# A change to a kernel

A Trainium2 kernel in raw Bass. Each change is traced through the code before it is run; then its result is given, and at the end why.

## The inputs

From the reference program:

~~~python
D_MODEL = 1024
BATCH = 1
SEQ = 512
DEPTH = 2
N_MIXERS = 2
RMS_EPS = 1e-6
L2_EPS = 1e-6
GDN_HEADS = 8
GDN_DK = 128
GDN_DV = 128
GDN_CONV = 4
GDN_CHUNK = 64
GDN_QK_WIDTH = GDN_HEADS * GDN_DK
GDN_V_WIDTH = GDN_HEADS * GDN_DV
GDN_IN_WIDTH = 2 * GDN_QK_WIDTH + 2 * GDN_V_WIDTH + 2 * GDN_HEADS
DIL_GROUPS = ((128, 1), (512, 4), (2048, 16))
N_DIL_GROUPS = 3
DIL_HEADS_PER_GROUP = 8
DIL_HEAD_DIM = 64
DIL_TOTAL_HEADS = N_DIL_GROUPS * DIL_HEADS_PER_GROUP
DIL_IN_WIDTH = 3 * DIL_TOTAL_HEADS * DIL_HEAD_DIM
DIL_OUT_WIDTH = DIL_HEADS_PER_GROUP * DIL_HEAD_DIM
ALIBI_MAX_BIAS = 8.0
FFN_HIDDEN = -(-8 * D_MODEL // (3 * 256)) * 256
GRID_W = 64
CTX_LEN = 256
HEAD_DIM = 64
NA_HEADS = 6
NA_WIN_R = 8
NA_WIN_C = 16
SG_GROUPS = 4
SG_CHUNK = 128
GQA_Q_HEADS = 6
GQA_KV_HEADS = 2
Q_BLOCK = 128
ROPE_THETA = 10000.0
D_A = NA_HEADS * HEAD_DIM
D_B = SG_GROUPS * HEAD_DIM
D_C = GQA_Q_HEADS * HEAD_DIM
D_MIX = D_A + D_B + D_C
D_KV_C = GQA_KV_HEADS * HEAD_DIM
N_MOD = 6
def setup_inputs(seed=0):
    out = dict(first_inputs(seed))
    for name, value in second_inputs(seed + 1).items():
        if name != "x":
            out[name + "_2"] = value
    return out
def setup_inputs(seed=0):
    import zlib
    import numpy as np
    out = dict(_drawn_inputs(seed))
    spreads = {}
    factors = {'norm_mix': 4.924,
     'norm_ffn': 4.906,
     'gdn_norm_w': 8.0,
     'dil_q_norm': 8.0,
     'dil_k_norm': 8.0,
     'b_mod_2': 3.411,
     'rpb_2': 40.598,
     'b_s_2': 31.312,
     'g_sgu_2': 31.084,
     'g_q_2': 8.0,
     'g_k_2': 8.0,
     'g_out_2': 8.0}
    for name, (base, spread) in spreads.items():
        noise = np.random.default_rng([zlib.crc32(name.encode()), seed]).standard_normal(out[name].shape)
        drawn = base * np.exp(spread * noise) if base else spread * noise
        out[name] = jnp.asarray(drawn.astype(out[name].dtype))
    for name, factor in factors.items():
        out[name] = (out[name] * factor).astype(out[name].dtype)
    return out
~~~

## The kernel

This version passes the check below. Parts that the changes do not touch are left out, as marked.

~~~python
from contextlib import ExitStack
from functools import partial
import numpy as np
import concourse.bass as bass
from concourse import mybir
F32 = mybir.dt.float32
F32R = mybir.dt.float32r
ALU = mybir.AluOpType
ACT = mybir.ActivationFunctionType
AX = mybir.AxisListType.X
M, A_, SUB = ALU.mult, ALU.add, ALU.subtract
S, LC, D = 512, 256, 1024
# ... lines 13 to 19 left out
C_NMIX, C_NFFN, C_GNW, C_CONV, C_DQ, C_DK, C_ALOG, C_DT = 0, 16, 32, 33, 129, 130, 131, 132
C_C, C_BMOD, C_GQ, C_GK, C_GOUT, C_LN, C_BS = 133, 149, 245, 247, 249, 265, 329
NCOL = 337
K_ID, K_ONE, K_BONE, K_EPS, K_SEL, K_SUM, K_RES = 0, 128, 256, 384, 389, 391, 398
# ... lines 24 to 30 left out
def constants():
# ... lines 32 to 60 left out
    for query, key in ((0, 0), (16, 8), (48, 32)):
        c, cc = query + i % 16, key + np.arange(256)[None, :] % 32
# ... lines 63 to 89 left out
    def at(self, *name):
        if self.counting and name not in self.stands:
            return None, 0
        return self.stands[name]
# ... lines 94 to 96 left out
    def done(self, *name):
        self.n += 16
        self.book.stands[name] = (self.sem, self.n)
        return self.sem, 16
# ... lines 101 to 107 left out
    def done(self, *name):
        self.n += 1
        self.book.note(name, self.sem, self.n)
        return self.sem, 1
    def mark(self, *name):
        self.book.note(name, self.sem, self.n)
    def wait_ge(self, sem, n):
        if n and self.seen.get(id(sem), 0) < n:
            self.seen[id(sem)] = n
            self.e.wait_ge(sem, n)
# ... lines 118 to 133 left out
        before, self.held[s] = self.held[s], name
        self.slot[name] = s
        return self.tiles[s], before
    def of(self, *name):
        return self.tiles[self.slot.get(name, 0)]
class Piece:
    def __init__(self, tag, n, load, col, kt, width, streams, final, evac, tok=False, fourth=False):
        self.tag, self.n, self.load, self.col, self.kt, self.width = tag, n, load, col, kt, width
# ... lines 142 to 156 left out
        self.key, self.hi, self.lo, self.n = key, hi, lo, n
# ... lines 158 to 205 left out
    def __init__(self, tag, streams, ready, scale, shift, gain=None, key=None, h=None, hi=None, lo=None):
        self.tag, self.streams, self.ready, self.scale, self.shift = tag, streams, ready, scale, shift
        self.gain, self.key, self.h, self.hi, self.lo = gain, key, h, hi, lo
# ... lines 209 to 212 left out
def build(nc, a, out):
    ctx = ExitStack()
    with ctx:
        def sb(name, shape):
            return ctx.enter_context(nc.sbuf_tensor(name, shape, F32))
        def sem(name):
            return ctx.enter_context(nc.semaphore(name))
# ... lines 220 to 225 left out
        X = sb("X", [128, 8, S])
        KC = sb("KC", [128, K_RES])
# ... lines 228 to 237 left out
        H = U[:, 0:4096].rearrange("p (a b) -> p a b", a=8)
# ... lines 239 to 244 left out
        e1, e64, ea2, one1, e128 = (KC[:, K_EPS + n:K_EPS + n + 1] for n in range(5))
        def col(n):
            return COL[:, n:n + 1]
# ... lines 248 to 257 left out
        at = book.at
# ... lines 259 to 266 left out
        PS = Ring(banks)
# ... lines 268 to 276 left out
        def bank(*name):
            ps, before = PS.take(*name)
            if before:
                pe.wait_ge(*at("ps", *before))
            return ps
# ... lines 282 to 293 left out
        def tp(outs):
            for o, i in outs:
                k = i.shape[0]
                x = pe.e.transpose(o, i, ident[0:k, 0:k])
            return x
        def activate(o, i, fn, **kw):
            if fn in (ACT.Exp, ACT.Ln) and act.table != "log":
                act.e.preload_act_table_set("natural_log_exp_and_others")
                act.table = "log"
            elif fn in (ACT.Silu, ACT.Gelu_apprx_tanh, ACT.Sigmoid):
                act.table = "other"
            return act.e.activation(o, i, fn, **kw)
        def act_square(src, n, *name):
# ... lines 307 to 309 left out
            activate(q[:, 0:n], src, ACT.Square).then_inc(*act.done("square", *name))
# ... lines 311 to 320 left out
        def act_rstd(n, scale, eps, *name):
            rr, before = RR.take(*name)
            act.wait_ge(*at("sum", *name))
            if before:
                act.wait_ge(*at("rr read", *before))
            activate(rr[:, 0:n], PS.of(*name)[:, 0:n], ACT.Ln, scale=scale, bias=eps).then_inc(*act.done("ps", *name))
            act.wait_ge(*at("ps", *name))
            activate(rr[:, 0:n], rr[:, 0:n], ACT.Exp, scale=-0.5).then_inc(*act.done("rstd", *name))
        def act_parts(key, hi, src, ks, ready):
            for k in ks:
                act.wait_ge(*at(*ready, k))
                activate(hi[:, k, :], src[:, k, :], ACT.Copy).then_inc(*act.done("x hi", key, k))
# ... lines 333 to 336 left out
        def dve_part(key, hi, lo, src, k):
            dve.wait_ge(*at("x hi", key, k))
            dve.e.tensor_tensor(lo[:, k, :], src[:, k, :], hi[:, k, :], SUB).then_inc(*dve.done("x lo", key, k))
        def dve_parts(key, hi, lo, src, kt):
            for k in range(kt):
                dve_part(key, hi, lo, src, k)
        def dve_rms_parts(tag, w, key, hi, lo, src):
            dve.wait_ge(*at("rstd", tag))
            for k in range(9):
                if k < 8:
                    dve.e.scalar_tensor_tensor(src[:, k, :], X[:, k, :], col(w + k), RR.of(tag)[:, 0:S], M, M).then_inc(
# ... lines 348 to 355 left out
        def columns(tag, c0, c1, kt, streams, evac):
            out_ = []
            for c in range(c0, c1, 512):
                w = min(512, c1 - c)
                out_ += [Piece(tag, (c - c0) // 128 + j, (tag, (c - c0) // 512), j, kt, 128, streams,
                               j == w // 128 - 1, evac) for j in range(w // 128)]
            return out_
# ... lines 363 to 383 left out
        def pe_products(pieces, wh, lead=1, between={}):
            for p in pieces:
                WH_OF[p.tag] = wh
            head = pieces[:lead]
            last = [s for s, x in enumerate(head[0].streams) if x][0]
            for what, p, n, s in steps(pieces, lead):
                if what == "evac":
                    if p.evac.pe:
                        p.evac.pe(n, s, PS.of(*product_name(p, n, s)), product_name(p, n, s))
                    continue
                if what == "split":
                    continue
                if p.tok:
                    pe_token_products(p, view(wh_of(p)[:, 0:int(np.prod(p.shape()))], p.shape()),
                                      p.pick(ring_lo[WSLOT.of(p.load)]))
                    pe_read(p)
                    continue
                early = lead > 1 and p in head
                group = [p] if not early else head if p is head[-1] else []
                for g in group:
                    bank(*product_name(g, g.n, s))
                    if early:
                        PS.keep(*product_name(g, g.n, s))
                    pe.wait_ge(*at("w lo", g.tag, g.n))
                for k in range(p.kt):
                    for g in group:
                        t = pe_tile(g, s, PS.of(*product_name(g, g.n, s)), k)
                        if k == p.kt - 1:
# ... lines 412 to 417 stand in the diff
                    if s == (last if early else g.ends_on()):
                        pe_read(g)
        def pe_read(p):
            pe.mark("wh read", p.tag, p.n)
            if p.final:
                pe.mark("ring read", p.load)
        def pe_token_products(p, hi, lo):
# ... lines 425 to 445 left out
        def act_split(p, wh):
            t, before = wh.take(p.tag, p.n)
            hi = view(t[:, 0:int(np.prod(p.shape()))], p.shape())
            act.wait_ge(*at("filled", p.load))
            if before:
                act.wait_ge(*at("wh read", *before))
            activate(hi, p.pick(ring[WSLOT.of(p.load)]), ACT.Copy).then_inc(*act.done("w hi", p.tag, p.n))
        def dve_split(p, wh):
            i = WSLOT.of(p.load)
            hi = view(wh.of(p.tag, p.n)[:, 0:int(np.prod(p.shape()))], p.shape())
            dve.wait_ge(*at("w hi", p.tag, p.n))
            dve.e.tensor_tensor(p.pick(ring_lo[i]), p.pick(ring[i]), hi, SUB).then_inc(*dve.done("w lo", p.tag, p.n))
        def act_products(pieces, wh, ahead=0, lead=1, taken=(), behind={}):
            for what, p, n, s in steps(pieces, lead):
                if what == "split" and p not in pieces[:ahead]:
                    act_split(p, wh)
                    if pieces.index(p) in behind:
                        behind[pieces.index(p)]()
                elif what == "evac" and p.evac.act and (p.tag, n, s) not in taken:
                    p.evac.act(n, s, PS.of(*product_name(p, n, s)), product_name(p, n, s))
        def dve_products(pieces, wh, ahead=0, lead=1):
            for what, p, n, s in steps(pieces, lead):
                if what == "split" and p not in pieces[:ahead]:
                    dve_split(p, wh)
                elif what == "evac" and p.evac.dve:
                    p.evac.dve(n, s, PS.of(*product_name(p, n, s)), product_name(p, n, s))
# ... lines 472 to 479 left out
            dve.e.tensor_tensor(X[:, n, :], X[:, n, :], ps, A_).then_inc(*dve.done("ps", *name))
# ... lines 481 to 527 left out
        def act_ffn_w_in(tag, c, ps=(0, 1)):
            for p in ps:
# ... lines 530 to 532 left out
                activate(WI[p][0], ffn_in_half(tag, c, p, ring), ACT.Copy).then_inc(*act.done("wi hi", tag, c, p))
        def dve_ffn_w_in(tag, c, ps=(0, 1), final=True):
            for p in ps:
                dve.wait_ge(*at("wi hi", tag, c, p))
                dve.e.tensor_tensor(WI[p][1], ffn_in_half(tag, c, p, ring), WI[p][0], SUB).then_inc(
# ... lines 538 to 540 left out
        def act_ffn_w_out(tag, c):
            act.wait_ge(*at("filled", (tag, "out", c // 2)))
            if c == 10:
                act.wait_ge(*at("gate up", tag, 10))
            elif c:
                act.wait_ge(*at("down", tag, c - 1))
            activate(WO(c)[0], ffn_out_half(tag, c, ring), ACT.Copy).then_inc(*act.done("wo hi", tag, c))
        def dve_ffn_w_out(tag, c):
            dve.wait_ge(*at("wo hi", tag, c))
            dve.e.tensor_tensor(WO(c)[1], ffn_out_half(tag, c, ring), WO(c)[0], SUB).then_inc(*dve.done("wo lo", tag, c))
# ... lines 551 to 557 left out
        def pe_ffn(tag, ns, then=None, mid={}, between={}, last=None):
# ... lines 559 to 639 left out
        def dve_ffn_gate(tag, ns, c, j, s):
# ... lines 641 to 646 left out
            dve.e.tensor_tensor(g[:, 0:n], SQ.of("gate", *name)[:, 0:n], PS.of("ffn", *name, 1)[:, 0:n], M).then_inc(
# ... lines 648 to 651 left out
            dve.e.tensor_tensor(lo, g[:, 0:n], hi, SUB).then_inc(*dve.done("tg read", *name))
# ... lines 653 to 659 left out
        def act_ffn(tag, ns, then=None, early=None, mid={}, taken=(), inner={}, outer={}):
# ... lines 661 to 685 left out
        def dve_ffn(tag, ns, take_out, then=None, early=None, mid={}, taken=(), last=None, inner={}):
# ... lines 687 to 723 left out
        def act_ffn1(tag, before, then=None, early=None, mid={}):
# ... lines 725 to 729 left out
        def pool_ffn1(tag, before, mid={}):
# ... lines 731 to 734 left out
        def pe_ffn1(tag, then=None, mid={}, last=None):
            pe_ffn(tag, [S], then, mid, {}, last)
        def dve_ffn1(tag, before, l, then=None, early=None, mid={}, last=None):
# ... lines 738 to 802 left out
        def dve_norm_weights(N, P):
            J = N.J
            if N.gain is not None:
                dve.wait_ge(*at("norm sums", N.tag))
                dve.e.reduce_sum(P.g5s, P.g5, AX).then_inc(*dve.done("norm sum", N.tag))
            dve.wait_ge(*at("norm weights", N.tag))
            for s in N.streams:
                dve.e.tensor_tensor(P.cbr[s][:, :, 2 * J:3 * J], P.cb[s][:, :, 0:J], P.cbr[s][:, :, 0:J], SUB).then_inc(
                    *dve.done("norm column", N.tag, s))
        def pe_norm_columns(N, P):
# ... lines 813 to 818 left out
            if N.gain is not None:
                ps = bank("consts", N.tag)
                pe.wait_ge(*at("norm sum", N.tag))
                pe.e.matmul(ps[:, 0:5], ones, P.g5s, start=True, stop=True).then_inc(*pe.done("consts", N.tag))
        def act_norm_columns(N, P):
            J = N.J
            for s in N.streams:
                for i in range(2):
                    act.wait_ge(*at("columns", N.tag, s, i))
                    activate(P.ct[s][0:3 * J, 512 * i:512 * i + 512], PS.of("columns", N.tag, s, i)[0:3 * J, :],
                             ACT.Copy).then_inc(*act.done("ps", "columns", N.tag, s, i))
        def dve_norm_consts(N):
# ... lines 831 to 838 left out
            dve.e.tensor_tensor(CS[:, 7:8], CS[:, 4:5], CS[:, 6:7], SUB).then_inc(*dve.done("consts there", N.tag))
# ... lines 840 to 858 left out
        def act_sums(N, s):
# ... lines 860 to 864 left out
            activate(rr[:, 0:n], PS.of("stat", N.tag, s)[:, 0:n], ACT.Copy).then_inc(*act.done("ps", "stat", N.tag, s))
# ... lines 866 to 876 left out
        def norm_rows(eng, N, s, part):
# ... lines 878 to 887 left out
            def parts(i, j):
# ... lines 889 to 891 left out
                eng.e.tensor_tensor(RWR[s][:, :, j:2 * j], v, RWR[s][:, :, 0:j], SUB).then_inc(
# ... lines 893 to 1063 left out
        def pe_attention(tag, steps_, side, ready):
            for nm in ready:
                pe.wait_ge(*at(*nm))
            for n in range(len(steps_) + 3):
# ... lines 1068 to 1089 left out
                if n >= 3:
                    m = n - 3
                    ps = bank(tag, m, "value")
                    for e, job in enumerate(steps_[m]):
                        vals = job[1]
# ... lines 1095 to 1180 left out
        def sp_mod(l, c):
            fill_cols(("mod", l, c), a["w_mod"][l][:, c * 512:(c + 1) * 512], 8, 512)
# ... lines 1183 to 1225 left out
        GC, BT, EG, KB, GL, TL, CD = (arena(o_ + 32 * n, 4, 8) for n in range(7))
# ... lines 1227 to 1307 left out
        def pe_gates_turned():
            ps, pb = bank("gates turned"), bank("beta turned")
# ... lines 1310 to 1316 left out
        def dve_gates_turned():
            ps, pb = PS.of("gates turned"), PS.of("beta turned")
# ... lines 1319 to 1343 left out
        def qkv_pieces(hg):
            out_ = []
# ... lines 1346 to 1407 left out
        def pe_heads(hg, i):
# ... lines 1409 to 1412 left out
            if 5 <= i <= 8:
# ... lines 1414 to 1417 left out
                pg, pb = bank("g row", hg, h), bank("beta row", hg, h)
# ... lines 1419 to 1641 left out
        def act_gdn(hg):
# ... lines 1643 to 1650 left out
            for c in range(4):
                act.wait_ge(*at("k turned", hg, c))
                for h in range(4):
                    activate(hs4(kbe[:, c, :], h), hs4(PS.of("k turned", hg, c), h), ACT.Copy,
                             scale=KB[:, c, h0 + h:h0 + h + 1]).then_inc(*act.done("k beta decayed", hg, c, h))
# ... lines 1656 to 1768 left out
        QD, KD, VD = arena(0, 12, 512), arena(6144, 12, 512), arena(12288, 4, 1536)
# ... lines 1770 to 1803 left out
        def dil_pieces():
            out_ = columns("dil q", 0, 1536, 8, [h_dil], head_norm(QD, col(C_DQ), 1.0, e64))
# ... lines 1806 to 1918 left out
                dve.e.tensor_copy(ROWS_[0:8, :], ps[0:8, :]).then_inc(*dve.done("ps", "dil meet", z, 0))
# ... lines 1920 to 1923 left out
                dve.e.tensor_copy(SB_[z], p2).then_inc(*dve.done("ps", "dil meet", z, 1))
# ... lines 1925 to 1941 left out
                dve.e.tensor_copy(ROWS_[0:4, :], ps[0:4, :]).then_inc(*dve.done("ps", "dil meet", z, 2))
# ... lines 1943 to 1947 left out
        def act_dil_meet(z):
            act.wait_ge(*at("dil d", z, 1))
            activate(SC_[z], SC_[z], ACT.Exp).then_inc(*act.done("dil e", z))
# ... lines 1951 to 2011 left out
        def act_dil_bias(h):
            act.wait_ge(*at("di"))
            for g, (o0, o1) in enumerate(((0, 256), (256, 384), (384, 512))):
                slope = float(2.0 ** (-8.0 * (g * 8 + h + 1) / 24))
                activate(BI[h % 4][:, o0:o1], DI[:, o0:o1], ACT.Copy, scale=slope).then_inc(
# ... lines 2017 to 2070 left out
        def act_dil_out():
            for p in dil_out_pieces()[0:2]:
                act_split(p, WHDO)
            for j in range(4):
                act.wait_ge(*at("dil o", j))
                activate(f_hi[:, j, :], PS.of("dil o", j), ACT.Copy).then_inc(*act.done("x hi", "o dil", j))
            act_products(dil_out_pieces(), WHDO, 2, 2)
        def dve_dil_out():
            for p in dil_out_pieces()[0:2]:
                dve_split(p, WHDO)
            for j in range(4):
                dve.wait_ge(*at("x hi", "o dil", j))
                dve.e.tensor_tensor(f_lo[:, j, :], PS.of("dil o", j), f_hi[:, j, :], SUB).then_inc(
# ... lines 2084 to 2086 left out
        XC = view(U[:, UN - 2048:UN], (8, LC))
        HC = view(U[:, UN - 4096:UN - 2048], (8, LC))
# ... lines 2089 to 2095 left out
        QA, QAX, KA, KAX = take(3, S), take(3, LC), take(3, S), take(3, LC)
        VA, VAX = take(4, 384), take(2, 384)
        ZB, ZBX = take(4, 512), take(2, 512)
        QC, QCX, KCx, KCX = take(3, S), take(3, LC), take(1, S), take(1, LC)
        VC, VCX = take(4, 128), take(2, 128)
# ... lines 2101 to 2112 left out
        STS, SG, SCR = take(6, 24), take(24), take(384)
        assert spare + 4096 + 2048 + 3072 <= 4096 + AMAX
        MASK, CO, SI, RM = NM[:, 0:768], NM[:, 768:1280], NM[:, 1280:1792], NM[:, 1792:1920]
        HP = [[view(ru(o, 8 * n), (8, n)) for o in (hi, lo)]
              for hi, lo, n in ((spare, 0, S), (spare + 4096, UN - 4096, LC))]
        XS, HS, NS2 = [X, XC], [H, HC], [S, LC]
        OT = H[:, :, :].rearrange("p a b -> p (a b)").rearrange("p (a b) -> p a b", a=4)
        OTX = HC.rearrange("p a b -> p (a b)").rearrange("p (a b) -> p a b", a=2)
        OTS = [OT, OTX]
        MGv = [part_views(4096, 20480, 8, S), part_views(8192, 10240, 8, LC)]
        WHM, WHO = [wh_ring(spare + 6144, i) for i in ((0, 1, 2), (2, 1, 0))], [wh_ring(24576) for _ in range(2)]
# ... lines 2124 to 2138 left out
        def gated(l, g, ready, N, then={}):
            def on_dve(n, s, ps, name):
# ... lines 2141 to 2143 left out
                dve.e.scalar_tensor_tensor(x, ps[:, 0:NS2[s]], MODS[l][:, 8 * g + n, s:s + 1], x, M, A_).then_inc(
# ... lines 2145 to 2152 left out
        def streams(l):
            out_ = [Stream((("ln mix", l), s), rows_of(HP[s][0], 8), rows_of(HP[s][1], 8), NS2[s]) for s in range(2)]
            return out_, (out_ if l == 0 else out_[:1])
        def store(dsts, scale=1.0):
            def on_act(n, s, ps, name):
                act.wait_ge(*at(*name))
                activate(dsts[s][:, n, :], ps[:, 0:dsts[s].shape[2]], ACT.Copy, scale=scale).then_inc(
                    *act.done("ps", *name))
            return Evac(act=on_act)
        def store_queries(n, s, ps, name):
# ... lines 2163 to 2165 left out
            activate(QA[:, n, :].rearrange("p (j r c) -> p j r c", j=4, r=8),
                     ps.rearrange("p (r j c) -> p j r c", r=8, j=4), ACT.Copy, scale=0.125).then_inc(
# ... lines 2168 to 2174 left out
        def turned(l):
# ... lines 2176 to 2188 left out
            def on_dve(n, s, ps, name):
                dst, w = place(n, s), NS2[s]
                rr = RR.of("head", name)[:, 0:w]
                dve.wait_ge(*at("rstd", "head", name))
                dve.e.scalar_tensor_tensor(dst, ps[:, 0:w], col((C_GQ if n < 3 else C_GK) + l), rr, M, M).then_inc(
# ... lines 2194 to 2204 left out
        def in_pieces(l):
            both, qs = streams(l)
            out_ = columns(("ka", l), 0, 384, 8, both, store((KA, KAX)))
# ... lines 2208 to 2241 left out
        def act_ctx_mid():
            N = N_IN[0]
            def load():
                act.wait_ge(*at("end", "dil out", "pe"))
                act.e.dma_start(XC, a["ctx"]).then_inc(*lane("xc").done("xc in"))
            def squares():
                act_norm_columns(N, P_FFN)
                act.wait_ge(*at("xc in"))
                for k in range(8):
                    activate(HC[:, k, :], XC[:, k, :], ACT.Square).then_inc(*act.done("square", N.tag, 1, k))
# ... lines 2252 to 2359 left out
        def act_in(l):
# ... lines 2361 to 2394 left out
            act_products(in_pieces(l), WHM[l], 3, 3, taken, {4 + k: partial(act_y, N, 0, k) for k in range(8 * l)})
            act.mark("end", ("in", l), "act")
        def dve_in(l):
# ... lines 2398 to 2403 left out
            dve_products(in_pieces(l), WHM[l], 3, 3)
# ... lines 2405 to 2417 left out
        def mix_outs(l):
            return [(0, t) for t in range(4)] + ([(1, t) for t in range(2)] if l == 0 else [])
# ... lines 2420 to 2422 left out
        def sp_values(l):
            for t in range(4):
                sp.wait_ge(*at("ps", "product", ("va", l), t, 0))
            if l:
                sp.wait_ge(*at("end", ("mix", 0), "pe"))
            for j in range(4):
                for r in range(8):
                    p0 = 64 * (r % 2) + KEY_COLUMN[j]
                    sp.e.dma_start(VW[32 * (r % 4):32 * (r % 4) + 32, 2 * j + r // 4, :],
                                   VA[p0:p0 + 32, r // 2, :]).then_inc(*lane("vw").done("vw", l))
# ... lines 2433 to 2438 stand in the diff
                for j in range(4):
                    jobs = []
                    for e, h in enumerate((2 * a, 2 * a + 1)):
                        pb, hv = slice(64 * e, 64 * e + 64), slice(h * 64, (h + 1) * 64)
                        qv = QA[pb, a, 128 * j:128 * j + 128]
                        kv = columns_of(KA[pb, a, :], KEY_COLUMN[j], 32)
                        jobs.append(([([(qv, kv, 0), (qv, KAX[pb, a, :], 256)], 512, local_bias(h, j))],
                                     [VW[:, 2 * j + i, hv] for i in range(2)] + [VAX[:, i, hv] for i in range(2)],
                                     OT[:, j, hv], ("bias", "mix", l, h)))
                    out_.append(jobs)
                if l == 0:
                    for t in range(2):
                        jobs = []
                        for e, h in enumerate((2 * a, 2 * a + 1)):
                            pb, hv = slice(64 * e, 64 * e + 64), slice(h * 64, (h + 1) * 64)
                            jobs.append(([([(QAX[pb, a, t * 128:(t + 1) * 128], KAX[pb, a, :], 0)], 256, None)],
# ... lines 2455 to 2476 stand in the diff
        def pool_bias(l):
            pool.e.memset(EZ, 0.0).then_inc(*pool.done("bias zero", l))
            for h in range(6):
                pool.wait_ge(*at("rpb", l, h))
                pool.wait_ge(*at("nm", l))
                pool.e.tensor_tensor(EB[h % 4], EB[h % 4], MASK, A_).then_inc(*pool.done("bias", "mix", l, h))
        def gate_tiles(l, i):
            s, t = mix_outs(l)[i]
            zb = (ZB, ZBX)[s]
            return STS[:, i, :], zb[:, t, 0:256], zb[:, t, 256:512], OTS[s][:, t, 384:640]
        def dve_gating(l, i, part):
# ... lines 2488 to 2492 left out
            elif part == 1:
                dve.wait_ge(*at("gate rstd", l, i))
                dve.e.tensor_scalar(vv, vv, st[:, 16:17], st[:, 18:19], SUB, M).then_inc(*dve.done("gate norm", l, i))
                dve.wait_ge(*at("gate norm", l, i))
                dve.wait_ge(*at("gs", l))
                dve.e.tensor_tensor(vv, vv, GS, M).then_inc(*dve.done("gate v", l, i))
            else:
                dve.wait_ge(*at("gate mix", l, i))
                for g in range(4):
                    dve.e.scalar_tensor_tensor(o[:, g * 64:(g + 1) * 64],
                                               PS.of("gate mix", l, i)[:, g * 64:(g + 1) * 64],
                                               col(C_BS + 4 * l + g), u[:, g * 64:(g + 1) * 64], A_, M).then_inc(
                        *dve.done("gate out", l, i, g))
                dve.mark("ps", "gate mix", l, i)
        def act_gating(l, i, part):
            st, u, vv, o = gate_tiles(l, i)
            if part == 0:
                act.wait_ge(*at("bn all", l, i))
                activate(st[:, 18:19], st[:, 17:18], ACT.Ln, bias=e1).then_inc(*act.done("gate ln", l, i))
                act.wait_ge(*at("gate ln", l, i))
                activate(st[:, 18:19], st[:, 18:19], ACT.Exp, scale=-0.5).then_inc(*act.done("gate rstd", l, i))
        def pe_gating(l, i, part):
            st, u, vv, o = gate_tiles(l, i)
            if part == 2:
                ps = bank("gate mix", l, i)
                pe.wait_ge(*at("gate v", l, i))
                pe.wait_ge(*at("ws", l))
                for g in range(4):
# ... lines 2521 to 2527 stand in the diff
            cc = SG[:, c0:c0 + len(outs)]
            act.wait_ge(*ready)
            for n, (s, t) in enumerate(outs):
                if n:
                    act.wait_ge(*at("group sum", l, i, n - 1))
                activate(SCR[:, 0:hi - lo], OTS[s][:, t, lo:hi], ACT.Square, accum_out=cc[:, n:n + 1]).then_inc(
                    *act.done("group sum", l, i, n))
            act.wait_ge(*at("group sum", l, i, len(outs) - 1))
            activate(cc, cc, ACT.Ln, scale=1.0 / (hi - lo), bias=e1).then_inc(*act.done("group ln", l, i))
            act.wait_ge(*at("group ln", l, i))
            activate(cc, cc, ACT.Exp, scale=-0.5).then_inc(*act.done("group rstd", l, i))
        def dve_group(l, i):
            lo, hi, c0 = GROUPS[i]
            dve.wait_ge(*at("group rstd", l, i))
            for n, (s, t) in enumerate(mix_outs(l)):
                dve.e.tensor_scalar(OTS[s][:, t, lo:hi], OTS[s][:, t, lo:hi], SG[:, c0 + n:c0 + n + 1], None, M
# ... lines 2544 to 2550 stand in the diff
                pe.wait_ge(*at("group out", l, group_of(k)))
                if s == 0 and k < 3:
                    for t in range(4):
                        x = pe.e.transpose(columns_of(ps, 16 * t, 16), OT[:, t, k * 128:(k + 1) * 128], ident)
                else:
                    x = tp([(ps[:, t * 128:(t + 1) * 128], OTS[s][:, t, k * 128:(k + 1) * 128])
                            for t in range(NS2[s] // 128)])
                x.then_inc(*pe.done("back", l, k, s))
        def act_back(l, k):
            for s in range(2 - l):
                act.wait_ge(*at("back", l, k, s))
# ... lines 2562 to 2567 stand in the diff
            n1 = local + 3
            gate = {2 + 3 * i + part: (i, part) for i in range(len(mix_outs(l))) for part in range(3)}
# ... lines 2570 to 2575 stand in the diff
                sp_bias(l, h)
            steps_, third, n1, gate, back = side_steps(l)
            for n in range(len(steps_)):
                if n == third:
                    sp.wait_ge(*at("step", ("mix", l), n - 1))
# ... lines 2581 to 2593 stand in the diff
                if n in gate:
# ... lines 2595 to 2609 stand in the diff
            def side(n):
                if n in gate:
                    act_gating(l, *gate[n])
                if n == n1:
                    act_group(l, 1, at("step", tag, n - 1))
                if n == n1 + 1:
# ... lines 2616 to 2627 stand in the diff
            def side(n):
                if n in gate:
                    dve_gating(l, *gate[n])
                if n == n1 + 1:
                    dve_group(l, 1)
                if n == n1 + 2:
                    dve_group(l, 2)
                if l == 0:
# ... lines 2636 to 2644 stand in the diff
        def o_pieces(l, pe_then={}, act_then={}, dve_then={}):
            N, P, ready = N_POST[l], P_O, ("y", ("ln mix", 1)) if l else ("alpha x",)
            def on_pe(n, s, ps, name):
                if s and n % 2:
                    pe_stat(N, P, s, n // 2)
                if s == 0 and n in (2, 4, 6):
                    pe_stat(N, P, s, n // 2 - 1)
                if s == 0 and n in pe_then:
                    pe_then[n]()
            def on_act(n, s, ps, name):
                act_z_square(N, s, n)
                if s == 0 and n in act_then:
                    act_then[n]()
            evac = Evac(pe=on_pe, act=on_act, dve=gated(l, 2, ready, N, dve_then))
            x = columns(("w o", l), 0, 1024, 8, merge_streams(l)[:1], evac)
# ... lines 2660 to 2676 stand in the diff
            def early():
                if l == 0:
                    act_sums(N, 1)
                act_norm_columns(N, P_O)
            then = {0: early, 4: lambda: act_ffn_w_in(tag, 0, [1]), 5: lambda: act_ffn_w_in(tag, 0, [0])}
            if l == 0:
# ... lines 2683 to 2708 stand in the diff
                    dve_tile(N, 1, i)
            def first():
                dve_norm_consts(N)
# ... lines 2712 to 2718 stand in the diff
            def ranks(k0):
                for k in range(k0, k0 + 4):
                    pe_rank(N, P_O, 1, k)
            def third():
                ranks(4)
                PS.release("spread", N.tag, 1)
            then = {0: lambda: pe_norm_columns(N, P_O)}
# ... lines 2726 to 2732 stand in the diff
            def second():
                pe_sums(N, 0)
            def fourth_():
                for i in range(3):
                    pe_rank(N, P_O, 0, i)
            def tile(k):
                if k < 5:
                    pe_rank(N, P_O, 0, k + 3)
# ... lines 2741 to 2743 left out
            between = {"tile": tile}
            if l == 0:
                between["last"] = lambda: pe_norm_columns(N_IN[1], P_FFN)
                between.update({1: lambda: pe_stat(N, P_O, 0, 3), (1, 3): second, 3: lambda: (pe_spread(N, 0), fourth_())})
            else:
                between[0] = lambda: (pe_stat(N, P_O, 0, 3), second(), pe_spread(N, 0), fourth_())
            mid = {} if l == 0 else {8: lambda: pe_norm_columns(N_END, P_FFN)}
            pe_ffn(tag, ns, None, mid, between, pe_in_last(1) if l == 0 else pe_end_last)
        def act_ffn2(l):
            N, tag, ns = N_POST[l], ("ffn2", l), NS2[:2 - l]
# ... lines 2754 to 2780 left out
        def dve_ffn2(l):
            N, tag, ns = N_POST[l], ("ffn2", l), NS2[:2 - l]
# ... lines 2783 to 2806 left out
                dve.e.scalar_tensor_tensor(x, ps, MODS[l][:, 40 + m, s:s + 1], x, M, A_).then_inc(*dve.done("ps", *name))
# ... lines 2808 to 2810 left out
        def pool_ffn2(l):
# ... lines 2812 to 2828 left out
            if l == 0:
                pool.wait_ge(*at("gate up", tag, 10))
# ... lines 2831 to 2845 left out
        def act_end():
# ... lines 2847 to 2852 left out
            for k in range(8):
                act.wait_ge(*at("rank", N_END.tag, 0, k))
                activate(X[:, k, :], PS.of("rank", N_END.tag, 0, k)[:, 0:S], ACT.Copy).then_inc(
# ... lines 2856 to 2986 left out
def layout(i):
    f = np.float32
    A = {k: np.ascontiguousarray(v) for k, v in i.items()}
# ... lines 2990 to 3011 left out
    cc = np.stack([feat(A["c_2"][0]), feat(A["c_ctx_2"])], axis=2)
# ... lines 3013 to 3042 left out
~~~

## The check

Each version is built for the chip and then run in the instruction-level simulator with its race detector on. The run must end, and the outputs must be finite and agree with the reference within bounds. A version can fail by a data race, a semaphore race, a deadlock, NaN or inf, wrong values, a read of memory that it has not written, or a refusal by the build. The simulator fills memory that was never written with NaN and refuses most reads of bytes that still belong to an earlier tile.

## Change 1, to the kernel above

~~~diff
--- before.py
+++ after.py
@@ -412,6 +412,8 @@
                             t.then_inc(*pe.done(*product_name(g, g.n, s)))
                     if early and group and s in between:
                         between[s](k)
+                if (p.tag, p.n) in between:
+                    between[p.tag, p.n]()
                 for g in group:
                     if early:
                         PS.release(*product_name(g, g.n, s))
@@ -2433,6 +2435,8 @@
         def local_bias(h, j):
             x = eb + 768 * (h % 4) + 256 * (0, 1, 1, 2)[j]
             return U[:, x:x + 2 * (ez - x)].rearrange("p (a b) -> p a b", a=2)[:, :, 0:256]
+        def third_groups(l):
+            return ([[(1, 0), (1, 1)]] if l == 0 else []) + [[(0, t)] for t in range(4)]
         def mix_steps(l):
             out_ = []
             for a in range(3):
@@ -2455,22 +2459,19 @@
                                          [VAX[:, i, hv] for i in range(2)], OTX[:, t, hv], None))
                         out_.append(jobs)
             local = len(out_)
-            for tile in range(3):
-                for t in range(4):
+            for s, t in [x for group in third_groups(l) for x in group]:
+                for tile in range(3):
+                    jobs = []
                     for g in range(2):
                         pb, hv, h = slice(64 * g, 64 * g + 64), slice(g * 64, (g + 1) * 64), 3 * g + tile
-                        qv = QC[pb, tile, t * 128:(t + 1) * 128]
-                        out_.append([([([(qv, KCx[pb, 0, :], 0)], 512, None), ([(qv, KCX[pb, 0, :], 0)], 256, None)],
-                                      [VC[:, i, hv] for i in range(4)] + [VCX[:, i, hv] for i in range(2)],
-                                      OT[:, t, 640 + h * 64:704 + h * 64], None)])
-                if l == 0:
-                    for t in range(2):
-                        jobs = []
-                        for g in range(2):
-                            pb, hv, h = slice(64 * g, 64 * g + 64), slice(g * 64, (g + 1) * 64), 3 * g + tile
-                            jobs.append(([([(QCX[pb, tile, t * 128:(t + 1) * 128], KCX[pb, 0, :], 0)], 256, None)],
-                                         [VCX[:, i, hv] for i in range(2)], OTX[:, t, 640 + h * 64:704 + h * 64], None))
-                        out_.append(jobs)
+                        q = (QC, QCX)[s][pb, tile, t * 128:(t + 1) * 128]
+                        banks_ = [([(q, KCX[pb, 0, :], 0)], 256, None)]
+                        vals = [VCX[:, i, hv] for i in range(2)]
+                        if s == 0:
+                            banks_ = [([(q, KCx[pb, 0, :], 0)], 512, None)] + banks_
+                            vals = [VC[:, i, hv] for i in range(4)] + vals
+                        jobs.append((banks_, vals, OTS[s][:, t, 640 + h * 64:704 + h * 64], None))
+                    out_ += [jobs] if s else [[job] for job in jobs]
             return out_, local
         def sp_bias(l, h):
             sp.e.dma_start(EB[h % 4], a["rpb"][l, h]).then_inc(*lane(f"rpb{h % 4}").done("rpb", l, h))
@@ -2521,7 +2522,7 @@
                     t = pe.e.matmul(ps[:, g * 64:(g + 1) * 64], WS[:, g, :], vv[:, g * 64:(g + 1) * 64],
                                     start=True, stop=True)
                 t.then_inc(*pe.done("gate mix", l, i))
-        GROUPS = {1: (384, 640, 0), 2: (0, 384, 6), 3: (640, 1024, 12)}
+        GROUPS = {1: (384, 640, 0), 2: (0, 384, 6)}
         def act_group(l, i, ready):
             lo, hi, c0 = GROUPS[i]
             outs = mix_outs(l)
@@ -2544,7 +2545,7 @@
                                     ).then_inc(*dve.done("group out", l, i, n))
             dve.mark("group out", l, i)
         def group_of(k):
-            return 2 if k < 3 else 1 if k < 5 else 3
+            return 2 if k < 3 else 1
         def pe_back(l, k):
             for s in range(2 - l):
                 ps = bank("back", l, k, s)
@@ -2562,6 +2563,60 @@
                 activate(MGv[s][2][:, k, :], PS.of("back", l, k, s)[:, 0:NS2[s]], ACT.Copy,
                          scale=col(C_GOUT + 8 * l + k)).then_inc(*act.done("ps", "back", l, k, s))
                 act.mark("merged", l, s, k)
+        def third_end(l, g):
+            return mix_steps(l)[1] + 6 * g + 5
+        def third_cols(l, g):
+            outs, t = third_groups(l)[g], NS2[third_groups(l)[g][0][0]] // 128
+            return slice(12 + mix_outs(l).index(outs[0]), 12 + mix_outs(l).index(outs[-1]) + 1), slice(
+                outs[0][1] * 128, (outs[-1][1] + 1) * 128)
+        def act_third(l, g):
+            outs, cc = third_groups(l)[g], SG[:, third_cols(l, g)[0]]
+            act.wait_ge(*at("out", ("mix", l), third_end(l, g)))
+            for n, (s, t) in enumerate(outs):
+                if n:
+                    act.wait_ge(*at("third sum", l, g, n - 1))
+                activate(SCR, OTS[s][:, t, 640:1024], ACT.Square, accum_out=cc[:, n:n + 1]).then_inc(
+                    *act.done("third sum", l, g, n))
+            act.wait_ge(*at("third sum", l, g, len(outs) - 1))
+            activate(cc, cc, ACT.Ln, scale=1.0 / 384, bias=e1).then_inc(*act.done("third ln", l, g))
+            act.wait_ge(*at("third ln", l, g))
+            activate(cc, cc, ACT.Exp, scale=-0.5).then_inc(*act.done("third rstd", l, g))
+        def dve_third(l, g):
+            cc = SG[:, third_cols(l, g)[0]]
+            dve.wait_ge(*at("third rstd", l, g))
+            for n, (s, t) in enumerate(third_groups(l)[g]):
+                dve.e.tensor_scalar(OTS[s][:, t, 640:1024], OTS[s][:, t, 640:1024], cc[:, n:n + 1], None, M).then_inc(
+                    *dve.done("third out", l, g, n))
+        def pe_third(l, g):
+            for n, (s, t) in enumerate(third_groups(l)[g]):
+                ps = bank("third", l, g, n)
+                pe.wait_ge(*at("third out", l, g, n))
+                tp([(ps[:, i * 128:(i + 1) * 128], OTS[s][:, t, (5 + i) * 128:(6 + i) * 128]) for i in range(3)]).then_inc(
+                    *pe.done("third", l, g, n))
+        def act_third_out(l, g):
+            for n, (s, t) in enumerate(third_groups(l)[g]):
+                act.wait_ge(*at("third", l, g, n))
+                for i in range(3):
+                    activate(MGv[s][2][:, 5 + i, t * 128:(t + 1) * 128], PS.of("third", l, g, n)[:, i * 128:(i + 1) * 128],
+                             ACT.Copy, scale=col(C_GOUT + 8 * l + 5 + i)).then_inc(
+                        *act.done(*(("third merged", l, g, n, i) if i < 2 else ("ps", "third", l, g, n))))
+            act.mark("third merged", l, g)
+        def pool_third(l, g):
+            s, c = third_groups(l)[g][0][0], third_cols(l, g)[1]
+            pool.wait_ge(*at("third merged", l, g))
+            pool.e.tensor_copy(MGv[s][0][:, 5:8, c], MGv[s][2][:, 5:8, c]).then_inc(*pool.done("third hi", l, g))
+        def dve_third_low(l, g):
+            s, c = third_groups(l)[g][0][0], third_cols(l, g)[1]
+            dve.wait_ge(*at("third hi", l, g))
+            dve.e.tensor_tensor(MGv[s][1][:, 5:8, c], MGv[s][2][:, 5:8, c], MGv[s][0][:, 5:8, c], SUB).then_inc(
+                *dve.done("third lo", l, g))
+            if s or g == len(third_groups(l)) - 1:
+                for k in range(5, 8):
+                    dve.mark("x lo", ("merge", l, s), k)
+        def third_at(l, delay):
+            return {third_end(l, g) + delay: g for g in range(len(third_groups(l)) - 1)}
+        def last_third(l):
+            return len(third_groups(l)) - 1
         MODS_0, MODS_1 = mods_at(1), mods_at(3)
         def side_steps(l):
             steps_, local = mix_steps(l)
@@ -2570,6 +2625,9 @@
             back = {n1 + 4 + 2 * k: k for k in range(5)}
             return steps_, local // 3, n1, gate, back
         def sp_mix(l):
+            if l == 0:
+                for c in range(2):
+                    sp_mod(1, c)
             for e in ("pe", "dve", "act"):
                 sp.wait_ge(*at("end", ("in", l), e))
             for h in range(4):
@@ -2581,13 +2639,25 @@
                     sp_bias(l, 4)
                     sp_bias(l, 5)
                 if l == 0:
-                    for c in range(12):
-                        if MODS_1[c, 0] == n:
+                    for c in range(2, 12):
+                        if MODS_1[c - 2, 0] == n:
                             sp_mod(1, c)
         def pool_mix(l):
             for e in ("pe", "dve", "act"):
                 pool.wait_ge(*at("end", ("in", l), e))
             pool_bias(l)
+            steps_, third, n1, gate, back = side_steps(l)
+            third_ = third_at(l, 7)
+            for n in range(len(steps_) + 3):
+                for s in range(2 - l):
+                    if n in back:
+                        k = back[n]
+                        pool.wait_ge(*at("merged", l, s, k))
+                        pool.e.tensor_copy(MGv[s][0][:, k, :], MGv[s][2][:, k, :]).then_inc(
+                            *pool.done("x hi", ("merge", l, s), k))
+                if n in third_:
+                    pool_third(l, third_[n])
+            pool_third(l, last_third(l))
         def pe_mix(l):
             steps_, third, n1, gate, back = side_steps(l)
             def side(n):
@@ -2595,15 +2665,16 @@
                     pe_gating(l, *gate[n])
                 if n in back:
                     pe_back(l, back[n])
+                if n in third_:
+                    pe_third(l, third_[n])
                 if l == 0:
                     for c, half in MODS_1:
                         if MODS_1[c, half] == n:
                             pe_mod(1, c, half)
+            third_ = third_at(l, 6)
             pe.wait_ge(*at("vw", l))
             pe_attention(("mix", l), steps_, side, (("end", ("in", l), "act"), ("end", ("in", l), "dve")))
             pe.mark("end", ("mix", l), "pe")
-            for k in range(5, 8):
-                pe_back(l, k)
         def act_mix(l):
             steps_, third, n1, gate, back = side_steps(l)
             tag = ("mix", l)
@@ -2616,12 +2687,19 @@
                     act_group(l, 2, at("step", tag, n - 1))
                 if n in back:
                     act_back(l, back[n])
+                if n in third_:
+                    act_third(l, third_[n])
+                if n in third_back:
+                    act_third_out(l, third_back[n])
+                if n in splits:
+                    act_split(o_pieces(l)[splits[n]], WHO[l])
+            third_, third_back, splits = third_at(l, 4), third_at(l, 7), o_splits(l)
             act_attention(tag, steps_, side)
             act.mark("end", tag, "act")
+            act_third(l, last_third(l))
             act.wait_ge(*at("end", tag, "pe"))
-            act_group(l, 3, at("end", tag, "dve"))
-            for k in range(5, 8):
-                act_back(l, k)
+            act_split(o_pieces(l)[2], WHO[l])
+            act_third_out(l, last_third(l))
         def dve_mix(l):
             steps_, third, n1, gate, back = side_steps(l)
             tag = ("mix", l)
@@ -2636,9 +2714,21 @@
                     for c, half in MODS_1:
                         if MODS_1[c, half] == n:
                             dve_mod(1, c, half)
+                if n - 2 in back:
+                    for s in range(2 - l):
+                        dve_part(("merge", l, s), *MGv[s], back[n - 2])
+                if n in third_:
+                    dve_third(l, third_[n])
+                if n in low:
+                    dve_third_low(l, low[n])
+                if n in splits:
+                    dve_split(o_pieces(l)[splits[n]], WHO[l])
+            third_, low, splits = third_at(l, 5), third_at(l, 8), o_splits(l)
             dve_attention(tag, steps_, side)
             dve.mark("end", tag, "dve")
-            dve_group(l, 3)
+            dve_third(l, last_third(l))
+            dve_split(o_pieces(l)[2], WHO[l])
+            dve_third_low(l, last_third(l))
         def merge_streams(l):
             return [Stream(("merge", l, s), rows_of(MGv[s][0], 8), rows_of(MGv[s][1], 8), NS2[s])
                     for s in range(2 - l)]
@@ -2660,17 +2750,15 @@
             if l:
                 return x
             return columns(("w o", l, "ctx"), 0, 1024, 8, [None, merge_streams(l)[1]], evac) + x
+        def o_splits(l):
+            n = len(mix_steps(l)[0])
+            return {n - 2: 0, n: 1}
         def sp_o(l):
             if l == 0:
                 fill_columns(("w o", l, "ctx"), a["w_o"][l], 8)
             fill_columns(("w o", l), a["w_o"][l], 8)
         def act_o(l):
             N, tag = N_POST[l], ("ffn2", l)
-            for s in range(2 - l)[::-1]:
-                for k in range(1, 8, 2):
-                    act.wait_ge(*at("merged", l, s, k))
-                    activate(MGv[s][0][:, k, :], MGv[s][2][:, k, :], ACT.Copy).then_inc(
-                        *act.done("x hi", ("merge", l, s), k))
             def parts(k0, k1):
                 for k in range(k0, k1):
                     act_norm_part(N, 1, k)
@@ -2683,26 +2771,19 @@
                 then.update({1: lambda: (act_rows(N, 1, 0), act_rows(N, 1, 1)), 2: lambda: act_spread(N, P_O, 1),
                              4: lambda: (act_ffn_w_in(tag, 0, [1]), parts(0, 4)), 5: lambda: (parts(4, 8), act_ffn_w_in(tag, 0, [0])),
                              7: lambda: act_residual(N, 1)})
-            act_products(o_pieces(l, act_then=then), WHO[l])
+            act_products(o_pieces(l, act_then=then), WHO[l], 3, 1 + l)
             act.mark("end", ("o", l), "act")
         def pool_o(l):
             N = N_POST[l]
             pool.wait_ge(*at("end", ("mix", l), "pe"))
-            pool.wait_ge(*at("group rstd", l, 3))
+            pool.wait_ge(*at("third rstd", l, last_third(l)))
             pool_norm_weights(N, P_O)
-            for s in range(2 - l)[::-1]:
-                for k in range(0, 8, 2):
-                    pool.wait_ge(*at("merged", l, s, k))
-                    pool.e.tensor_copy(MGv[s][0][:, k, :], MGv[s][2][:, k, :]).then_inc(
-                        *pool.done("x hi", ("merge", l, s), k))
             if l == 0:
                 for part in range(3):
                     pool_rows(N, 1, part)
             pool.mark("end", ("o", l), "pool")
         def dve_o(l):
             N, tag = N_POST[l], ("ffn2", l)
-            for s in range(2 - l)[::-1]:
-                dve_parts(("merge", l, s), MGv[s][0], MGv[s][1], MGv[s][2], 8)
             dve_norm_weights(N, P_O)
             def tiles(i0, i1):
                 for i in range(i0, i1):
@@ -2712,7 +2793,7 @@
             then = {1: first, 4: lambda: dve_ffn_w_in(tag, 0, [1], False), 5: lambda: dve_ffn_w_in(tag, 0, [0])}
             if l == 0:
                 then.update({4: lambda: (dve_ffn_w_in(tag, 0, [1], False), tiles(0, 4)), 5: lambda: (tiles(4, 9), dve_ffn_w_in(tag, 0, [0]))})
-            dve_products(o_pieces(l, dve_then=then), WHO[l])
+            dve_products(o_pieces(l, dve_then=then), WHO[l], 3, 1 + l)
             dve.mark("end", ("o", l), "dve")
         def pe_o(l):
             N = N_POST[l]
@@ -2726,7 +2807,11 @@
             if l == 0:
                 then.update({0: lambda: (pe_sums(N, 1), pe_norm_columns(N, P_O)), 2: lambda: pe_spread(N, 1),
                              3: lambda: ranks(0), 4: third, 5: lambda: pe_residual(N, 1)})
-            pe_products(o_pieces(l, pe_then=then), WHO[l])
+            def third_(k):
+                if k == 1:
+                    pe_third(l, last_third(l))
+            pe_products(o_pieces(l, pe_then=then), WHO[l], 1 + l,
+                        {0: third_} if l else {(("w o", l, "ctx"), 0): lambda: pe_third(l, last_third(l))})
             pe.mark("end", ("o", l), "pe")
         def pe_ffn2(l):
             N, tag, ns = N_POST[l], ("ffn2", l), NS2[:2 - l]
~~~

### Trace

1. Hunks in order.
   - `pe_products` gains a hook keyed `(p.tag, p.n)`, run after a piece's k loop.
   - `third_groups` is new. `mix_steps` puts the third part's tile loop inside the row loop, context rows first.
   - `GROUPS` loses group 3, and `group_of` follows.
   - New helpers: `act_third`, `dve_third`, `pe_third`, `act_third_out`, `pool_third`, `dve_third_low`. They touch OT/OTX columns 640:1024, SG from 12, SCR, one PSUM bank per row tile, and MGv rows 5:8.
   - `sp_mix` issues mod loads 0 and 1 up front, the rest two ahead.
   - `pool_mix` makes the hi parts of k 0..4. `dve_mix` makes the lo parts.
   - `act_mix` and `dve_mix` split the first three w_o pieces into WHO and ring_lo.
   - `act_o`, `pool_o`, `dve_o` lose those parts. Products use ahead 3 and lead `1 + l`. `pe_o` runs the last third.

2. Step counts. For l=0, local is 3·(4+2)=18.
   - Group 0 is `[(1, 0), (1, 1)]`: 2 rows × 3 tiles, one two-job step each by `out_ += [jobs] if s`, so 18..23.
   - Each stream 0 row gives 3 tiles × 2 single-job steps: 24..29, 30..35, 36..41, 42..47.
   - `third_end` = 18+6g+5 gives 23, 29, 35, 41, 47, the true last steps.
   - For l=1, local is 12 and the ends are 17, 23, 29, 35.
   - Head index h = 3g+tile and its output slice are unchanged. Values are VC (4) then VCX (2), matching key order 512 then 256. The permutation keeps the arithmetic.

3. Do all delayed stages fit the loop? `pe_attention` runs n to len+2: 50 for l=0, 38 for l=1. The longest delay is 8 on g < last: 41+8=49 and 29+8=37. The last parts of `back`, at n1+12, reach DVE two later: 35 and 29. Splits sit at len-2 and len. Nothing falls off the loop.

4. Does ACT read OT before DVE has written it? Value products of step m come at n=m+3, and `act_third` waits `at("out", ("mix", l), third_end(l, g))`. The place that notes "out" is in omitted lines, so its exact name cannot be confirmed. The delay of 4 fits a producer at m+3.

5. One middle group, l=0, g=1, row (0,0).
   - ACT at 33 squares into SCR, sum in SG column 12. Ln waits "third sum", Exp waits "third ln".
   - DVE at 34 waits "third rstd" and scales OT in place, incrementing "third out".
   - PE at 35 waits it and transposes three blocks into 384 columns, one bank.
   - ACT at 36 waits "third", makes three scaled copies, the last noting ("ps","third",..), then marks "third merged".
   - POOL at 36 waits that mark and copies hi. DVE at 37 waits "third hi" and subtracts.
   - Every read after a write has a wait, same-engine ones on ACT included. POOL touches only SBUF.

6. SG columns: `mix_outs` index of (1,0) is 4, so group 0 uses 16:18, row t uses 12+t, all under 24. Is SCR free when the next group starts? Each group waited its last sum before Ln, so yes.

7. Missing names for k 5..7? "x hi" for these k is no longer noted; "x lo" is marked in `dve_third_low` when `s or g == len - 1`. The low part follows "third hi", so an "x lo" wait covers both, and the DVE count covers earlier groups. `pe_tile` is omitted, so a separate "x hi" wait there cannot be seen.

8. Can POOL overwrite live operands with hi parts? Its first wait is "merged" for k=0, which follows `pe_back(0)` and group 2. Group 2 reads all of OT 0:384, so local attention has finished with QA, KA and VA. The last gating parts come at n=19 (l=0) and 13 (l=1), before n1=21 and 15. Offsets of several mix tensors are omitted; the visible order shows no conflict.

9. WHO lies at 24576 and is now written at n=len-2, with attention still live. Does a probability buffer sit there? Lines 2101 to 2112 are omitted, so this remains open; no printed line shows an overlap. Three slots hold pieces 0, 1 and 2 without reuse. Piece 3 reuses the first and waits "wh read".

10. Does the early split deadlock? `act_split` at 46 waits "filled" of (w o ctx, 0), issued in `sp_o` after `sp_mix`. `sp_mix` finishes once mod 11 is issued at `MODS_1[9, 0]`. `mods_at` is not printed, nor the SP call order. After its wait at step 6, SP needs, from the printed waits, only PE mod reads, which do not depend on ACT's split until after step 46 unless the table is very late.

11. Early mod loads: two DMAs precede the "end in" waits. `fill_cols` guards its slot, though its body is omitted. The bias loads for heads 4 and 5 at n=6 are needed at step 12. A load blocked near n=5 waits for a nearby PE mod, so no cycle appears.

12. PSUM rotation at the crowded step, l=0 n=29: `pe_back(2)` takes two banks, `pe_third(0)` two, perhaps one mod bank. Step 30 takes about five for scores, transposes and values. Reuse of `pe_third(0)`'s banks would come eight takes later, at PE's scores of step 30; ACT frees both banks in its side 30. ACT's side 30 needs nothing that PE does at step 30 or later, so no circle closes.

13. The tail for l=0. PE ends attention; ACT waits it, splits piece 2, then `act_third_out` waits "third" of g=4. PE issues that from the hook after context piece 0, whose operands are MGv[1] (marked at DVE n=31) and "w lo" 0 (n=46). Key (("w o",0,"ctx"),0) occurs with s=1 only, so the hook runs once. DVE: third, split 2, then low, waiting POOL, waiting ACT. No cycle.

14. The tail for l=1. Lead 2 puts pieces 0 and 1 together; `third_` fires at k=1. Both "w lo" were made at len-2 and len. k=0,1 use parts already marked, and k=5..7 wait for the low part, which needs only the transposes already issued. The two kept banks plus one fit.

15. Who overwrites OT while the last transpose reads? ACT's `act_third_out` waits "third" of the last group, which PE raises on its last transpose, before ACT starts `act_o`, and the Trainium skill (TensorE page) says matmuls complete in program order. `pool_norm_weights` now follows `pool_third(last)`, which waited "third merged", so it is later than those reads.

16. Weighing. No printed line gives a fault. The riskiest new accesses are the WHO writes at len-2 (placement unseen) and the part writes under live attention, the latter closed by `pool.wait_ge(*at("merged", l, s, k))` and "third hi". The remaining doubt is memory overlap in unseen lines, a race if real, and then a hang from load order. The forecast is that the version passes.

Verdict before the run: it passes the check (chance of passing: 78 in 100).

### Result

The version passed the check. It also gave the right result on a Trainium2 chip.

## Why change 1 passed

A near version deadlocked:

~~~text
DeadlockException: Deadlock detected!
simulate(): machine quiescent with 34 timeline(s) still parked — deadlock:
  core 0 I-20894: parked on SemWait { wait: SyncWait { sync_type: semaphore, id: 103, ant_name: Some("pool_result"), wait_mode: sem_ge_imm, wait_value: Some(192), wait_reg: None }, receive_overhead_ns: 7 }
  core 0 I-25373: parked on SemWait { wait: SyncWait { sync_type: semaphore, id: 101, ant_name: Some("dve_result"), wait_mode: sem_ge_imm, wait_value: Some(1443), wait_reg: None }, receive_overhead_ns: 8 }
[cut]
~~~

From that version to this one:

~~~diff
--- before.py
+++ after.py
@@ -2647,11 +2647,16 @@
                 pool.wait_ge(*at("end", ("in", l), e))
             pool_bias(l)
-            for k in range(5):
+            steps_, third, n1, gate, back = side_steps(l)
+            third_ = third_at(l, 7)
+            for n in range(len(steps_) + 3):
                 for s in range(2 - l):
-                    pool.wait_ge(*at("merged", l, s, k))
-                    pool.e.tensor_copy(MGv[s][0][:, k, :], MGv[s][2][:, k, :]).then_inc(
-                        *pool.done("x hi", ("merge", l, s), k))
-            for g in range(len(third_groups(l))):
-                pool_third(l, g)
+                    if n in back:
+                        k = back[n]
+                        pool.wait_ge(*at("merged", l, s, k))
+                        pool.e.tensor_copy(MGv[s][0][:, k, :], MGv[s][2][:, k, :]).then_inc(
+                            *pool.done("x hi", ("merge", l, s), k))
+                if n in third_:
+                    pool_third(l, third_[n])
+            pool_third(l, last_third(l))
         def pe_mix(l):
             steps_, third, n1, gate, back = side_steps(l)
~~~

The easiest place to break is the order of work on the Pool queue, because the DVE waits for Pool in the middle of attention. For l=0, n1 is 21. `back` falls at 25, 27, 29, 31, 33, and `third_at(l, 7)` puts group 0 at 30. The DVE runs `dve_third_low` for group 0 at 31, and its first wait is `dve.wait_ge(*at("third hi", l, g))`. In this version `if n in third_:` inside Pool's own step loop issues that copy after k=2 and before k=3, so it needs nothing from step 31 or later.

The near version ran all of `for k in range(5):` first. Pool then needed "merged" for k=4, which ACT makes at 33, before it could copy group 0. The DVE stood at 31, inside attention that PE and ACT need to reach 33. That closes the circle. For l=1 the numbers are 25 for the DVE's wait against 27 for k=4.

The message shows one timeline parked on "pool_result" at 192 and another on "dve_result" at 1443. These are likely the DVE's wait for "third hi" and a wait for the DVE's further progress; the message does not name the instructions. The rule comes from the code: a queue issues in order, so no item ahead of the one a consumer waits for may depend on a later step of that consumer.

The trace in hindsight. The forecast was right, but the deciding order was only half checked. Step 5 puts POOL at 36 and DVE at 37 for group 1, and step 8 names the "merged" wait for k=0. No step interleaves Pool's five k copies with its group copies, which is where the near version hung.

Step 13 is false in "MGv[1] (marked at DVE n=31)": rows 5 to 7 are marked at 31, but `dve_part` with `back[n - 2]` marks k=4 at 35. The conclusion stands, since "w lo" 0 comes at 46.

Steps 4, 7, 8, 9, 10, 11 and 12 rested on left-out lines or a rough bank count. The pass settles their doubts about the WHO placement, the load order and bank rotation for this version.

To carry over. When per-tile stages are moved into a step loop across several engines, list each queue's items by step number, and check that no item ahead of the one a consumer waits for depends on a later step of that consumer.
